# A change to a kernel

A Trainium2 kernel in Tile. Each change is traced through the code before it is run; then its result is given, and at the end why.

## The inputs

From the reference program:

~~~python
D_MODEL = 1024
BATCH = 1
SEQ = 1024
DEPTH = 1
CHUNK = 64
EPS = 1e-6
ATTN_HEAD_DIM = 64
ATTN_WIDTH = D_MODEL // 2
ATTN_HEADS = ATTN_WIDTH // ATTN_HEAD_DIM
LEFT_CHUNKS = 8
BAND = (LEFT_CHUNKS + 1) * CHUNK
REL_CLIP = 128
N_REL = 2 * REL_CLIP + 1
DN_HEAD_DIM = 128
DN_WIDTH = D_MODEL - ATTN_WIDTH
DN_HEADS = DN_WIDTH // DN_HEAD_DIM
CONV_WIDTH = 4
MIX_WIDTH = ATTN_WIDTH + DN_WIDTH
IN_PROJ_WIDTH = 3 * ATTN_WIDTH + 4 * DN_WIDTH + 2 * DN_HEADS
PEER_HEADS = 8
PEER_KEY_DIM = 256
PEER_HALF = PEER_KEY_DIM // 2
N_KEYS = 128
N_EXPERTS = N_KEYS * N_KEYS
PEER_TOPK = 16
PEER_BLOCK = 128
kernel_name = "hymba_chunkattn_gdn_peer_adaln"
~~~

The reference program's inputs, by name, type and shape:

~~~text
x: float32 [1, 1024, 1024]
c: float32 [1, 1024]
w_ada: float32 [1, 1024, 6144]
b_ada: float32 [1, 6144]
norm1_gain: float32 [1, 1024]
w_in: float32 [1, 1024, 3592]
attn_q_gain: float32 [1, 64]
attn_k_gain: float32 [1, 64]
attn_rel_bias: float32 [1, 8, 257]
attn_out_gain: float32 [1, 512]
dn_conv_w: float32 [1, 4, 1536]
dn_a_log: float32 [1, 4]
dn_dt_bias: float32 [1, 4]
dn_out_gain: float32 [1, 128]
w_out: float32 [1, 1024, 1024]
norm2_gain: float32 [1, 1024]
peer_w_query: float32 [1, 1024, 2048]
peer_query_gain: float32 [1, 256]
peer_sub_keys_1: float32 [1, 128, 128]
peer_sub_keys_2: float32 [1, 128, 128]
peer_expert_down: float32 [1, 16384, 1024]
peer_expert_up: float32 [1, 16384, 1024]
~~~

## The kernel

This version passes the check below.

~~~python
from contextlib import ExitStack
import numpy as np
import concourse.bass as bass
import concourse.tile as tile
from concourse import mybir
from concourse._compat import with_exitstack
import concourse._compat as _compat
def _quiet(msg, *args, **kwargs):
    pass
_compat.warn_once_per_call_stack = _quiet
try:
    bass.log.warn_once_per_call_stack = _quiet
except Exception:
    pass
F = mybir.dt.float32
BF = mybir.dt.float16
R = mybir.dt.float32r
I32 = mybir.dt.int32
U32 = mybir.dt.uint32
AF = mybir.ActivationFunctionType
OP = mybir.AluOpType
AX = mybir.AxisListType
PSUM = bass.MemoryType.PSUM
P = 128
D = 1024
S = 1024
NT = S // P
KD = D // P
AH, AD = 8, 64
DH, DD = 4, 128
PH, TOPK, NK = 8, 16, 128
NSLOT = PH * TOPK
EPS = 1e-6
BIG = 1e30
DENSE = (1, 2, 3, 4)
FRONT = {0: [('d', 0), ('u', 0)]}
LATE = [('d', 5), ('u', 5, 1), ('d', 6), ('u', 6, 1), ('d', 7), ('u', 7)]
SPARSE = tuple(t for t in range(NT) if t not in DENSE)
CT = len(DENSE)
T = CT * P
SCN = 4
NROW = 3
NMORE = 4
BANKS = {"P": 2, "D": 2, "M": 1, "O": 1}
RINGS = {'P': 4, 'D': 12, 'M': 4, 'O': 3, 'R': 2, 'G': 6}
XBUFS = {'P': 1, 'O': 1}
WBUFS = {'P': 4, 'O': 3}
STEP = 10000
PRI = {'P': -2000, 'D': -15000, 'M': -16000, 'O': -5000, 'R': 0, 'G': 5000, 'A': 60000, 'U': 59000, 'C': 2000000}
SPREAD = {('P', 0): 'PR', ('P', 1): 'PR', ('O', 6): 'ORR', ('D', 0): 'DDO'}
LAYOUT = 'acc more upp rawp wd dn hc gp'
DBUFS = dict(acc=1, more=NMORE, wd=SCN + 1, upp=SCN, hc=1, gp=3, dn=2, rawp=3)
FIRST = {'P': 1000, 'D': 1000, 'M': 1000, 'O': 1000, 'R': 1000, 'G': 1000}
NEARP = 3000
ADAP = 5000
SHIFT = {('P', 7): -4000, ('P', 5): 5000, ('R', 0): -5000, ('O', 0): -3000, ('O', 7): -13000, ('M', 5): -5000, ('D', 1): 2000, ('O', 6): 11000, ('P', 0): 5000, ('D', 3): -2000, ('R', 3): -3000, ('R', 4): -10000, ('D', 6): 3000, ('M', 4): 2000, ('D', 5): 5000, ('R', 6): 10000, ('G', 5): 1000, ('R', 1): -10000}
OLANE = {7: 'P'}
ONV = ''
SLOPE = {}
BANKS = dict(P=2,D=1,M=1,O=1,R=1)
GN = 2
GQ = 8
GT = mybir.dt.bfloat16 if GN == 3 else BF
GROUPS = [[0], [1, 2], [3, 4], [5, 6], [7]]
STARTS = [0, 16, 24] + [32 + 4 * k for k in range(5)] + [52 + k for k in range(8)]
LEVELS = (1, 2, 4, 8, 16, 32, 64)
def constants():
    i = np.arange(P)
    m, n = i[:, None], i[None, :]
    parts = [m == n, m <= n, m > n, np.where(n >= m, 0.0, -BIG)]
    for s in LEVELS:
        parts.append((m // (2 * s) == n // (2 * s)) & ((m // s) % 2 == 0) & ((n // s) % 2 == 1))
    parts.append(np.broadcast_to(np.arange(TOPK), (P, TOPK)))
    parts.append(np.broadcast_to(np.asarray(STARTS), (P, TOPK)))
    parts.append(np.ones((P, 1)))
    parts.append(np.broadcast_to(np.arange(P), (P, P)))
    return np.concatenate([np.asarray(x, np.float32) for x in parts], axis=1)
def lay_out(inp):
    g = {k: np.asarray(v) for k, v in inp.items()}
    o = {}
    o["x"] = g["x"][0]
    o["c"] = g["c"].reshape(KD, P).T
    o["w_ada"] = g["w_ada"][0].reshape(4, 2, P, 3, 4, 2, 256).transpose(3, 5, 0, 2, 1, 4, 6)
    o["b_ada"] = g["b_ada"][0].reshape(3, 4, 512).transpose(1, 0, 2)
    o["norm1_gain"] = g["norm1_gain"][0].reshape(KD, P).T
    w = g["w_in"][0]
    o["w_in"] = w[:, :3584].reshape(KD, P, 14, 256).transpose(2, 1, 0, 3)
    o["w_ab"] = w[:, 3584:].reshape(KD, P, 8).transpose(1, 0, 2)
    o["qk_gain"] = np.stack([np.tile(g["attn_q_gain"][0], 2), np.tile(g["attn_k_gain"][0], 2)], axis=1)
    rb = g["attn_rel_bias"][0]
    at = np.clip(np.arange(P)[:, None] + 128 - np.arange(256)[None, :], -128, 128) + 128
    o["attn_rel_bias"] = rb[:, at].transpose(1, 0, 2)
    o["far_bias"] = np.broadcast_to(rb[:, 256], (P, AH))
    o["mix_gain"] = np.concatenate([g["attn_out_gain"][0].reshape(4, P).T,
                                    np.broadcast_to(g["dn_out_gain"][0][:, None], (P, 4))], axis=1)
    o["dn_conv_w"] = g["dn_conv_w"][0].reshape(4, 12, P).transpose(2, 1, 0)
    o["dn_a_log"] = np.broadcast_to(g["dn_a_log"][0], (P, DH))
    o["dn_dt_bias"] = np.broadcast_to(g["dn_dt_bias"][0], (P, DH))
    o["w_out"] = g["w_out"][0].reshape(KD, P, 4, 256).transpose(2, 1, 0, 3)
    o["norm2_gain"] = g["norm2_gain"][0].reshape(KD, P).T
    o["peer_w_query"] = g["peer_w_query"][0].reshape(KD, P, 8, 256).transpose(2, 1, 0, 3)
    o["peer_query_gain"] = g["peer_query_gain"][0].reshape(2, P).T
    o["peer_sub_keys"] = np.stack([g["peer_sub_keys_1"][0].T, g["peer_sub_keys_2"][0].T], axis=1)
    o["peer_expert_down"] = g["peer_expert_down"][0]
    o["peer_expert_down_t"] = g["peer_expert_down"][0].reshape(NK, NK, KD, P).transpose(0, 3, 2, 1)
    o["peer_expert_up"] = g["peer_expert_up"][0]
    o["shape_consts"] = constants()
    return {k: np.ascontiguousarray(v) for k, v in o.items()}
@with_exitstack
def hybrid_layer(ctx, tc, a, out):
    nc = tc.nc
    V, A_, PE, G, SP = nc.vector, nc.scalar, nc.tensor, nc.gpsimd, nc.sync
    cpool = ctx.enter_context(tc.tile_pool(name="cpool", bufs=1))
    rows = ctx.enter_context(tc.tile_pool(name="rows", bufs=NROW))
    apool = ctx.enter_context(tc.tile_pool(name="apool", bufs=2))
    keep = ctx.enter_context(tc.tile_pool(name="keep", bufs=3))
    pyy = ctx.enter_context(tc.tile_pool(name="pyy", bufs=1, space=PSUM))
    fx = ctx.enter_context(ExitStack())
    pools_ = {}
    for n in "ROKMDP":
        pools_[n] = fx.enter_context(tc.tile_pool(name="lane" + n, bufs=1))
    fpool = pools_["K"]
    pools_["G"] = pools_["R"]
    banks = {n: fx.enter_context(tc.tile_pool(name="banks" + n, bufs=BANKS[n], space=PSUM)) for n in "ROMDP"}
    banks["G"] = banks["R"]
    cur = ["P"]
    spread, turn = [""], [0]
    where = {}
    def lane(name, base, f, *args, tile_=None):
        keep_ = cur[0], tc.cur_priority
        cur[0], tc.cur_priority = name, where.get((name, base), base)
        spread[0] = SPREAD.get((name, tile_), "")
        r = f(*args)
        where[name, base] = tc.cur_priority
        cur[0], tc.cur_priority = keep_
        spread[0] = ""
        return r
    def mm():
        tags = spread[0] or cur[0]
        turn[0] += 1
        return banks[tags[turn[0] % len(tags)]].tile([P, 512], F, name="mm", tag="mm")
    def lt(shape, dt, name, bufs, tag=None):
        return pools_[cur[0][0]].tile(list(shape), dt, name=name, tag=(tag or name) + cur[0], bufs=bufs)
    def rg(shape=(P, 512), dt=F):
        return lt(shape, dt, "rg", RINGS[cur[0]])
    def x4(name, shape=(P, D), dt=F):
        return lt(shape, dt, name, XBUFS[cur[0]], "x")
    def sm(n):
        return lt([P, n], F, f"s{n}", 4)
    def wtile(name):
        return lt([P, 4, 256], F, name, WBUFS[cur[0]], "w")
    rows_ = lambda t: slice(t * P, (t + 1) * P)
    def const(name, shape, pool=fpool, src=None):
        t = pool.tile(list(shape), F, name=name)
        SP.dma_start(t, a[name] if src is None else src)
        return t
    cT = const("c", [P, KD])
    g1T = const("norm1_gain", [P, KD])
    g2T = const("norm2_gain", [P, KD], pools_["O"])
    NL = len(LEVELS)
    kr = pools_["R"].tile([P, 2 * TOPK + 1 + P], F, name="kr")
    SP.dma_start(kr, a["shape_consts"][:, (4 + NL) * P:])
    ones_col = kr[:, 2 * TOPK:2 * TOPK + 1]
    ident = cpool.tile([P, P], F, name="ident")
    SP.dma_start(ident, a["shape_consts"][:, 0:P])
    sc = fpool.tile([P, KD], F, name="sc")
    A_.activation(sc, cT, AF.Silu)
    def load_w(name, n):
        ws = []
        for hf in range(2):
            w = wtile("w")
            SP.dma_start(w, a[name][n][:, 4 * hf:4 * hf + 4])
            ws += [w[:, k, :] for k in range(4)]
        return ws
    last = []
    def ada_bank(b):
        ps = mm()
        modr, bada = rg(), rg()
        for g in range(4):
            SP.dma_start(bada[32 * g:32 * g + 1], a["b_ada"][g:g + 1, b])
        for c in range(2):
            for kk in range(4):
                for k2 in range(2):
                    w = wtile("w")
                    last[:] = [SP.dma_start(w, a["w_ada"][b, c, kk][:, k2]).ins]
                    k = 2 * kk + k2
                    for q in range(4):
                        PE.matmul(ps[32 * q:32 * q + 1, c * 256:c * 256 + 256], sc[:, k:k + 1], w[:, q, :],
                                  start=(k == 0), stop=(k == KD - 1), skip_group_check=True)
        for q in range(4):
            r = slice(32 * q, 32 * q + 1)
            V.tensor_tensor(modr[r, :], ps[r, :], bada[r, :], OP.add)
        return modr
    def cols(dst, q0, modr, gain=None):
        for n in range(2):
            ps = mm()
            r = slice(32 * (q0 + n), 32 * (q0 + n) + 1)
            for j in range(4):
                PE.matmul(ps[:, j:j + 1], modr[r, j * P:(j + 1) * P], ones_col[r, :], start=True, stop=True,
                          skip_group_check=True)
            h = slice(4 * n, 4 * n + 4)
            if gain is None:
                V.tensor_copy(dst[:, h], ps[:, 0:4])
            else:
                V.scalar_tensor_tensor(dst[:, h], ps[:, 0:4], 1.0, gain[:, h], op0=OP.add, op1=OP.mult)
    sh1, a1 = (fpool.tile([P, KD], F, name=n) for n in ("sh1", "a1"))
    sh2, a2 = (pools_["O"].tile([P, KD], F, name=n) for n in ("sh2", "a2"))
    gated = tc.dram_tile([2, D], F, name="gated")
    modr = ada_bank(0)
    first_loads = last[0]
    cols(sh1, 0, modr)
    cols(a1, 2, modr, g1T)
    def store_row(dst, q0, modr):
        for n in range(2):
            r = slice(32 * (q0 + n), 32 * (q0 + n) + 1)
            SP.dma_start(gated[dst:dst + 1, n * 512:(n + 1) * 512], modr[r, :])
    def gate_row(dst, which, cs=slice(0, D)):
        SP.dma_start(dst, gated[which:which + 1, cs].to_broadcast([P, cs.stop - cs.start]))
        return dst
    def ada_rest():
        modr = ada_bank(1)
        store_row(0, 0, modr)
        cols(sh2, 2, modr)
        yield
        modr = ada_bank(2)
        cols(a2, 0, modr, g2T)
        store_row(1, 2, modr)
        yield
    kc = fpool.tile([P, (3 + NL) * P], F, name="kc")
    SP.dma_start(kc, a["shape_consts"][:, P:(4 + NL) * P])
    upto_m, after_m, causal = (kc[:, n * P:(n + 1) * P] for n in range(3))
    level = [kc[:, (3 + n) * P:(4 + n) * P] for n in range(NL)]
    tab16 = pools_["R"].tile([P, 2, TOPK], BF, name="tab16")
    iota_n = pools_["R"].tile([P, P, GQ], GT, name="iota_n")
    V.tensor_copy(iota_n, kr[:, 2 * TOPK + 1:][:, :, None].to_broadcast([P, P, GQ]))
    V.tensor_copy(tab16, kr[:, 0:2 * TOPK].rearrange("p (a b) -> p a b", a=2))
    ones_sq = fpool.tile([P, P], F, name="ones_sq")
    V.memset(ones_sq, 1.0)
    wab = const("w_ab", [P, KD, 8])
    qkg = const("qk_gain", [P, 2])
    V.tensor_scalar(qkg[:, 0:1], qkg[:, 0:1], AD ** -0.5, None, op0=OP.mult)
    neard = tc.dram_tile([P, AH, 256], F, name="neard")
    farb = const("far_bias", [P, AH])
    mixg = const("mix_gain", [P, KD])
    convw = const("dn_conv_w", [P, 12, 4])
    alog = const("dn_a_log", [P, DH])
    dtb = const("dn_dt_bias", [P, DH])
    qgain = const("peer_query_gain", [P, 2], pools_["O"])
    skT = const("peer_sub_keys", [P, 2, NK], pools_["O"])
    def near_bias():
        for p in range(4):
            near = rg((P, 2, 256))
            SP.dma_start(near, a["attn_rel_bias"][:, 2 * p:2 * p + 2])
            for h in range(2):
                V.tensor_scalar(near[:, h, :], near[:, h, :], farb[:, 2 * p + h:2 * p + h + 1], None, op0=OP.subtract)
            V.memset(near[0:64, :, 192:256], -BIG)
            SP.dma_start(neard[:, 2 * p:2 * p + 2], near)
            yield
    farm = fpool.tile([P, 384], F, name="farm")
    V.memset(farm, 0.0)
    V.memset(farm[64:128, 0:64], -BIG)
    na = fpool.tile([P, DH], F, name="na")
    A_.activation(na, alog, AF.Exp)
    V.tensor_scalar(na, na, -1.0, None, op0=OP.mult)
    def rsqrt(ss, n, scale):
        m, t = sm(n), sm(n)
        y = sm(n)
        V.tensor_scalar(m, ss, scale, EPS, op0=OP.mult, op1=OP.add)
        V.tensor_scalar(y.bitcast(I32), m.bitcast(I32), 1, None, op0=OP.logical_shift_right)
        V.tensor_scalar(y.bitcast(I32), y.bitcast(I32), -1.0, 1597463007.0, op0=OP.mult, op1=OP.add)
        for _ in range(3):
            V.scalar_tensor_tensor(t, y, -0.5, y, op0=OP.mult, op1=OP.mult)
            V.tensor_tensor(t, t, m, OP.mult)
            V.scalar_tensor_tensor(y, t, 1.5, y, op0=OP.add, op1=OP.mult)
        return y
    def b3(ap, n):
        return ap[:, :, None].to_broadcast([P, ap.shape[1], n])
    def v3(t, h):
        return t.rearrange("p (h d) -> p h d", h=h)
    def transpose4(src):
        ps = mm()
        for n in range(4):
            PE.transpose(ps[:, n * P:(n + 1) * P], src[:, n * P:(n + 1) * P], ident)
        return ps
    Sst = [fpool.tile([P, 512], F, name=f"state{n}") for n in range(2)]
    V.memset(Sst[0], 0.0)
    hist = fpool.tile([P, 12, 3], F, name="hist")
    V.memset(hist, 0.0)
    bgall = fpool.tile([P, NT, 8], F, name="bgall")
    ROUTE = {}
    x1d = tc.dram_tile([S, D], F, name="x1d")
    h2d = tc.dram_tile([S, D], F, name="h2d")
    h2Td = tc.dram_tile([CT, P, KD, P], F, name="h2Td")
    gd = tc.dram_tile([CT * 8, 2, P, 64, 16], F, name="gd")
    rec = tc.dram_tile([7, NT, P, 512], F, name="rec")
    QB, KB, VB, ZB, QA, KA, VA = range(7)
    def natural(hT, tiles, name, blk):
        ps = {t: mm() for t in tiles}
        for hf in range(2):
            w = load_w(name, 2 * blk + hf)
            for tt, t in enumerate(tiles):
                for k in range(KD):
                    PE.matmul(ps[t][:, hf * 256:hf * 256 + 256], hT[:, k, tt * P:(tt + 1) * P], w[k],
                              start=(k == 0), stop=(k == KD - 1), skip_group_check=True)
        return ps
    def transposed(hT, W, name, blk, n):
        per = 512 // W
        w = ps = None
        for c in range(n):
            if c % 2 == 0:
                w = load_w(name, (blk * n + c) // 2)
            if c % per == 0:
                ps = mm()
            for k in range(KD):
                PE.matmul(ps[:, (c % per) * W:(c % per + 1) * W], w[k][:, (c % 2) * P:(c % 2 + 1) * P], hT[:, k, :W],
                          start=(k == 0), stop=(k == KD - 1), skip_group_check=True)
            if c % per == per - 1:
                yield c - per + 1, per, ps
    def sumsq_heads(ps, h, ss=None):
        sq = rg()
        A_.activation(sq, ps, AF.Square)
        ss = sm(h) if ss is None else ss
        V.tensor_reduce(ss, v3(sq, h), AX.X, OP.add)
        return ss
    def norm_T(x, hT, tt, gain, shift):
        ss = sm(1)
        ss2 = sm(2)
        for q in range(2):
            junk = rg()
            A_.activation(junk, x[:, q * 512:(q + 1) * 512], AF.Square, accum_out=ss2[:, q:q + 1])
        V.tensor_tensor(ss, ss2[:, 0:1], ss2[:, 1:2], OP.add)
        r = rsqrt(ss, 1, 1.0 / D)
        xn = x
        A_.activation(xn, x, AF.Copy, scale=r)
        for q in range(2):
            ps = transpose4(xn[:, q * 512:(q + 1) * 512])
            for j in range(4):
                k = 4 * q + j
                A_.activation(hT[:, k, tt * P:(tt + 1) * P], ps[:, j * P:(j + 1) * P], AF.Identity,
                              bias=shift[:, k:k + 1], scale=gain[:, k:k + 1])
    def project(tiles):
        n = len(tiles)
        W = n * P
        hT = lt([P, KD, 256], F, "hT", 1)
        for tt, t in enumerate(tiles):
            x = x4("x")
            SP.dma_start(x, a["x"][rows_(t)])
            norm_T(x, hT, tt, a1, sh1)
            yield
        for tt, t in enumerate(tiles):
            ps = mm()
            for k in range(KD):
                PE.matmul(ps[:, 0:8], hT[:, k, tt * P:(tt + 1) * P], wab[:, k, :], start=(k == 0),
                          stop=(k == KD - 1))
            bg = bgall[:, t, :]
            e = sm(8)
            t8 = sm(8)
            v4 = sm(4)
            V.tensor_copy(bg[:, 0:4], ps[:, 0:4])
            V.tensor_tensor(bg[:, 4:8], ps[:, 4:8], dtb, OP.add)
            V.scalar_tensor_tensor(t8, bg, -1.0, bg, op0=OP.mult, op1=OP.min)
            A_.activation(e, t8, AF.Exp)
            V.tensor_scalar(v4, bg[:, 0:4], 0.0, None, op0=OP.min)
            A_.activation(v4, v4, AF.Exp)
            V.tensor_scalar(t8[:, 0:4], e[:, 0:4], 1.0, None, op0=OP.add)
            V.tensor_scalar(t8[:, 4:8], e[:, 4:8], 2.0, None, op0=OP.add)
            V.reciprocal(t8, t8)
            V.tensor_tensor(bg[:, 0:4], v4, t8[:, 0:4], OP.mult)
            z, z2, acc = sm(4), sm(4), sm(4)
            V.tensor_tensor(z, e[:, 4:8], t8[:, 4:8], OP.mult)
            V.tensor_tensor(z2, z, z, OP.mult)
            V.tensor_scalar(acc, z2, 1.0 / 17, None, op0=OP.mult)
            for m in (15, 13, 11, 9, 7, 5, 3):
                V.scalar_tensor_tensor(acc, acc, 1.0 / m, z2, op0=OP.add, op1=OP.mult)
            V.scalar_tensor_tensor(acc, acc, 1.0, z, op0=OP.add, op1=OP.mult)
            V.tensor_scalar(v4, bg[:, 4:8], 0.0, None, op0=OP.max)
            V.scalar_tensor_tensor(acc, acc, 2.0, v4, op0=OP.mult, op1=OP.add)
            V.tensor_tensor(bg[:, 4:8], acc, na, OP.mult)
            yield
        for blk in range(3):
            cvs = []
            for c0, per, ps in transposed(hT, W, "w_in", 3 + blk, 4):
                raw = lt([P, 524], F, "raw", 2)
                raw = raw[:, :per * (W + 3)].rearrange("p (a b) -> p a b", a=per)
                ch = slice(blk * 4 + c0, blk * 4 + c0 + per)
                V.tensor_copy(raw[:, :, 0:3], hist[:, ch, :])
                A_.activation(raw[:, :, 3:3 + W], v3(ps, per), AF.Copy)
                V.tensor_copy(hist[:, ch, :], raw[:, :, W:W + 3])
                for cc in range(per):
                    ch = blk * 4 + c0 + cc
                    cv = lt([P, 256], F, "cv", 4)
                    A_.activation(cv[:, :W], raw[:, cc, 0:W], AF.Copy, scale=convw[:, ch, 0:1])
                    for j in range(1, 4):
                        V.scalar_tensor_tensor(cv[:, :W], raw[:, cc, j:j + W], convw[:, ch, j:j + 1], cv[:, :W],
                                               op0=OP.mult, op1=OP.add)
                    A_.activation(cv[:, :W], cv[:, :W], AF.Silu)
                    cvs.append(cv)
                yield
            os_, ss = [], sm(4 * n)
            for tt, t in enumerate(tiles):
                ps = mm()
                for cc in range(4):
                    PE.transpose(ps[:, cc * P:(cc + 1) * P], cvs[cc][:, tt * P:(tt + 1) * P], ident)
                o = rg()
                if blk < 2:
                    A_.activation(o, ps, AF.Copy)
                    sumsq_heads(o, DH, ss[:, 4 * tt:4 * tt + 4])
                    os_.append(o)
                else:
                    V.tensor_tensor(v3(o, DH), v3(ps, DH), b3(bgall[:, t, 0:4], DD), OP.mult)
                    SP.dma_start(rec[VB, t], o)
                yield
            if blk < 2:
                r = rsqrt(ss, 4 * n, 1.0)
                if blk == 0:
                    V.tensor_scalar(r, r, DD ** -0.5, None, op0=OP.mult)
                for tt, t in enumerate(tiles):
                    o = os_[tt]
                    V.tensor_tensor(v3(o, DH), v3(o, DH), b3(r[:, 4 * tt:4 * tt + 4], DD), OP.mult)
                    SP.dma_start(rec[(QB, KB)[blk], t], o)
                yield
        for blk in range(3):
            ps_ = natural(hT, tiles, "w_in", blk)
            if blk < 2:
                qs_, ss = [], sm(8 * n)
                for tt, t in enumerate(tiles):
                    qs_.append(rg())
                    A_.activation(qs_[tt], ps_[t], AF.Copy)
                    sumsq_heads(qs_[tt], AH, ss[:, 8 * tt:8 * tt + 8])
                r = rsqrt(ss, 8 * n, 1.0 / AD)
                yield
            ps_ = [ps_.pop(t) for t in tiles] if blk == 2 else None
            for tt, t in enumerate(tiles):
                if blk == 2:
                    d = rg()
                    A_.activation(d, ps_[tt], AF.Copy)
                else:
                    qn = qs_[tt]
                    V.tensor_tensor(v3(qn, AH), v3(qn, AH), b3(r[:, 8 * tt:8 * tt + 8], AD), OP.mult)
                    pt = transpose4(qn)
                    d = qn
                    A_.activation(d, pt, AF.Copy, scale=qkg[:, blk:blk + 1])
                SP.dma_start(rec[(QA, KA, VA)[blk], t], d)
                yield
        ps_ = natural(hT, tiles, "w_in", 6)
        for tt, t in enumerate(tiles):
            zs = rg()
            A_.activation(zs, ps_[t], AF.Silu)
            SP.dma_start(rec[ZB, t], zs)
            yield
    def attention(t, mixT):
        m0 = max(0, 4 - t)
        nk = 5 - m0
        oa = rg()
        for p in range(4):
            cs = slice(p * P, (p + 1) * P)
            kv = lt([P, 11, P], F, "kv", 1)
            SP.dma_start(kv[:, 0, :], rec[QA, t][:, cs])
            for n, kind in ((1, KA), (6, VA)):
                SP.dma_start(kv[:, n + m0:n + 5, :],
                             rec[kind, t - 4 + m0:t + 1, :, cs].rearrange("m p c -> p m c"))
            near = lt([P, 2, 256], F, "near", 1)
            SP.dma_start(near, neard[:, 2 * p:2 * p + 2])
            ss_, rs = [], sm(2)
            for hh in range(2):
                hp = slice(hh * 64, hh * 64 + 64)
                s = lt([P, 640], F, "sx", 2)
                init = BIG
                for lo, hi, bias in ((m0, 3, farm[:, min(m0, 2) * P:]), (max(m0, 3), 5, near[:, hh, (max(m0, 3) - 3) * P:])):
                    if lo >= hi:
                        continue
                    ps = mm()
                    for m in range(lo, hi):
                        PE.matmul(ps[:, (m - lo) * P:(m - lo + 1) * P], kv[hp, 0, :], kv[hp, 1 + m, :], start=True,
                                  stop=True, skip_group_check=True)
                    mf = sm(1)
                    V.tensor_tensor_reduce(s[:, lo * P:hi * P], ps[:, :(hi - lo) * P], bias, -1.0, init, OP.add,
                                           OP.min, accum_out=mf)
                    init = mf
                A_.activation(s[:, m0 * P:], s[:, m0 * P:], AF.Exp, bias=mf, scale=-1.0, accum_out=rs[:, hh:hh + 1])
                ss_.append(s)
            yield
            blocks = [(hh, m) for hh in range(2) for m in range(m0, 5)]
            PT = {}
            for b0 in range(0, len(blocks), 4):
                part = blocks[b0:b0 + 4]
                pt = mm()
                for n, (hh, m) in enumerate(part):
                    PE.transpose(pt[:, n * P:(n + 1) * P], ss_[hh][:, m * P:(m + 1) * P], ident)
                d = rg()
                A_.activation(d[:, :len(part) * P], pt[:, :len(part) * P], AF.Copy)
                for n, bm in enumerate(part):
                    PT[bm] = d[:, n * P:(n + 1) * P]
            po = mm()
            for hh in range(2):
                for m in range(m0, 5):
                    PE.matmul(po[:, hh * 64:hh * 64 + 64], PT[hh, m], kv[:, 6 + m, hh * 64:hh * 64 + 64],
                              start=(m == m0), stop=(m == 4), skip_group_check=True)
            V.reciprocal(rs, rs)
            V.tensor_tensor(v3(oa[:, cs], 2), v3(po[:, 0:P], 2), b3(rs, AD), OP.mult)
            yield
        junk = rg()
        ss = sm(1)
        A_.activation(junk, oa, AF.Square, accum_out=ss)
        r = rsqrt(ss, 1, 1.0 / 512)
        A_.activation(oa, oa, AF.Copy, scale=r)
        ps = transpose4(oa)
        for j in range(4):
            A_.activation(mixT[:, j, :], ps[:, j * P:(j + 1) * P], AF.Copy, scale=mixg[:, j:j + 1])
        yield
    def heads(f):
        ps = mm()
        for h in range(DH):
            f(ps[:, h * P:(h + 1) * P], slice(h * P, (h + 1) * P))
        return ps
    def copy(ps, scale=1.0):
        d = rg()
        A_.activation(d, ps, AF.Copy, scale=scale)
        return d
    def mul(eng, d, s, w):
        eng.tensor_tensor(v3(d, DH), v3(s, DH), w, OP.mult)
    def tri(ap):
        return ap[:, None, :].to_broadcast([P, DH, P])
    def delta(t, mixT):
        bg = bgall[:, t, :]
        beta, g = bg[:, 0:4], bg[:, 4:8]
        S0, S1 = Sst[t % 2], Sst[(t + 1) % 2]
        qn, kn, vb = rg(), rg(), rg()
        for d, kind in ((kn, KB), (qn, QB), (vb, VB)):
            SP.dma_start(d, rec[kind, t])
        ug = rg()
        V.tensor_tensor(v3(ug, DH), tri(upto_m), b3(g, P), OP.mult)
        ps = mm()
        for n, lhs in enumerate((upto_m, after_m, ones_sq)):
            PE.matmul(ps[:, 4 * n:4 * n + 4], lhs, g, start=True, stop=True, skip_group_check=True)
        e3 = lt([P, 12], F, "e3", 2)
        A_.activation(e3, ps[:, 0:12], AF.Exp)
        ps = mm()
        PE.matmul(ps, after_m, ug, start=True, stop=True)
        dec = ug
        V.tensor_tensor(v3(dec, DH), v3(ps, DH), tri(causal), OP.add)
        A_.activation(dec, dec, AF.Exp)
        kb = rg()
        mul(V, kb, kn, b3(beta, DD))
        kT = copy(transpose4(kn))
        kbT = copy(transpose4(kb))
        yield
        LT = rg()
        ps = heads(lambda o, h: PE.matmul(o, kT[:, h], kbT[:, h], start=True, stop=True, skip_group_check=True))
        V.tensor_tensor(LT, ps, dec, OP.mult)
        U = rg()
        V.tensor_tensor(v3(U, DH), v3(LT, DH), tri(level[0]), OP.mult)
        V.scalar_tensor_tensor(v3(U, DH), v3(U, DH), -1.0, tri(ident), op0=OP.mult, op1=OP.add)
        T_ = copy(transpose4(U))
        yield
        AT = rg()
        side = iter(delta_side(kb, qn, kn, e3, kT, AT, dec))
        for n in range(1, NL):
            C = rg()
            V.tensor_tensor(v3(C, DH), v3(LT, DH), tri(level[n]), OP.mult)
            Xm = copy(heads(lambda o, h: PE.matmul(o, C[:, h], T_[:, h], start=True, stop=True,
                                                   skip_group_check=True)))
            next(side, None)
            if n < NL - 1:
                p2 = heads(lambda o, h: PE.matmul(o, U[:, h], Xm[:, h], start=True, stop=True,
                                                  skip_group_check=True))
                V.tensor_tensor(T_, T_, p2, OP.subtract)
            p3 = heads(lambda o, h: PE.matmul(o, Xm[:, h], U[:, h], start=True, stop=True, skip_group_check=True))
            V.tensor_tensor(U, U, p3, OP.subtract)
            yield
        qgT = QG.pop()
        wT = copy(heads(lambda o, h: PE.matmul(o, kb[:, h], U[:, h], start=True, stop=True,
                                               skip_group_check=True)), scale=-1.0)
        def f(o, h):
            PE.matmul(o, U[:, h], vb[:, h], start=True, stop=False, skip_group_check=True)
            PE.matmul(o, wT[:, h], S0[:, h], start=False, stop=True, skip_group_check=True)
        vn = copy(heads(f))
        yield
        zs = rg()
        SP.dma_start(zs, rec[ZB, t])
        pk = heads(lambda o, h: PE.matmul(o, kn[:, h], vn[:, h], start=True, stop=True, skip_group_check=True))
        for h in range(DH):
            hs = slice(h * P, (h + 1) * P)
            V.scalar_tensor_tensor(S1[:, hs], S0[:, hs], e3[:, 8 + h:9 + h], pk[:, hs], op0=OP.mult, op1=OP.add)
        def f(o, h):
            PE.matmul(o, qgT[:, h], S0[:, h], start=True, stop=False, skip_group_check=True)
            PE.matmul(o, AT[:, h], vn[:, h], start=False, stop=True, skip_group_check=True)
        ps = heads(f)
        ob = copy(ps)
        ss = sumsq_heads(ob, DH)
        r = rsqrt(ss, DH, 1.0 / DD)
        V.tensor_tensor(v3(ob, DH), v3(ob, DH), b3(r, DD), OP.mult)
        V.tensor_tensor(ob, ob, zs, OP.mult)
        yield
        ps = transpose4(ob)
        A_.activation(mixT[:, 4:8, :], v3(ps, 4), AF.Copy, scale=mixg[:, 4:5])
        yield
    QG = []
    def scale4(d, w):
        for h in range(DH):
            hs = slice(h * P, (h + 1) * P)
            A_.activation(d[:, hs], d[:, hs], AF.Copy, scale=w[:, h:h + 1])
    def delta_side(kb, qn, kn, e3, kT, AT, dec):
        qT = copy(transpose4(qn))
        ps = heads(lambda o, h: PE.matmul(o, kT[:, h], qT[:, h], start=True, stop=True, skip_group_check=True))
        V.tensor_tensor(AT, ps, dec, OP.mult)
        yield
        scale4(qn, e3[:, 0:4])
        yield
        QG.append(copy(transpose4(qn)))
        yield
        scale4(kb, e3[:, 0:4])
        yield
        scale4(kn, e3[:, 4:8])
        yield
    def output(t, mixT):
        x = x4("x1")
        SP.dma_start(x, a["x"][rows_(t)])
        for nb in range(2):
            ps = natural(mixT, [t], "w_out", nb)[t]
            cs = slice(nb * 512, (nb + 1) * 512)
            tmp = rg()
            gate_row(tmp, 0, cs)
            V.tensor_tensor(tmp, ps, tmp, OP.mult)
            V.tensor_tensor(x[:, cs], x[:, cs], tmp, OP.add)
            yield
        h2T = lt([P, KD, P], F, "h2T", 1, "h2T" if cur[0] == "O" else "hT")
        SP.dma_start(x1d[rows_(t)], x)
        norm_T(x, h2T, 0, a2, sh2)
        yield
        if t in DENSE:
            SP.dma_start(h2Td[DENSE.index(t)], h2T)
        else:
            h2 = x4("h2")
            for q in range(2):
                ps = mm()
                for j in range(4):
                    PE.transpose(ps[:, j * P:(j + 1) * P], h2T[:, 4 * q + j, :], ident)
                A_.activation(h2[:, q * 512:(q + 1) * 512], ps, AF.Copy)
            SP.dma_start(h2d[rows_(t)], h2)
        yield
        nb = 2 if cur[0] == "O" else 1
        v12 = lt([P, 16, TOPK], F, "v12", nb)
        i12 = lt([P, 16, TOPK], U32, "i12", nb)
        ssq = lt([P, PH], F, "ssq", nb)
        for blk in range(4):
            (_, _, ps), = transposed(h2T, P, "peer_w_query", blk, 4)
            q, sq = rg(), rg()
            A_.activation(sq, ps, AF.Square)
            for c in range(2):
                A_.activation(q.rearrange("p (a c n) -> p c a n", c=2, n=P)[:, c],
                              ps.rearrange("p (a c n) -> p c a n", c=2, n=P)[:, c], AF.Copy, scale=qgain[:, c:c + 1])
            yield
            pq = mm()
            for cc in range(4):
                PE.matmul(pq[:, cc // 2:cc // 2 + 1], sq[:, cc * P:(cc + 1) * P], ones_col, start=(cc % 2 == 0),
                          stop=(cc % 2 == 1), skip_group_check=True)
            V.tensor_copy(ssq[:, 2 * blk:2 * blk + 2], pq[:, 0:2])
            ps = mm()
            for cc in range(4):
                PE.matmul(ps[:, cc * P:(cc + 1) * P], q[:, cc * P:(cc + 1) * P], skT[:, cc % 2, :], start=True, stop=True,
                          skip_group_check=True)
            sc_ = copy(ps)
            for cc in range(4):
                top16(sc_[:, cc * P:(cc + 1) * P], P, v12[:, 4 * blk + cc, :], i12[:, 4 * blk + cc, :])
                yield
        TOP[t] = v12, i12, ssq
    def top16(src, width, vals, idx):
        wk = lt([P, P], F, "wk", 2)
        V.max(vals[:, 0:8], src)
        V.max_index(idx[:, 0:8], vals[:, 0:8], src)
        V.match_replace(wk[:, :width], vals[:, 0:8], src, -3e38)
        V.max(vals[:, 8:16], wk[:, :width])
        V.max_index(idx[:, 8:16], vals[:, 8:16], wk[:, :width])
    TOP = {}
    def choose(t):
        v12, i12, ssq = TOP.pop(t)
        NC_ = 60
        v1 = v12.rearrange("p (h c) k -> p h c k", c=2)[:, :, 0, :]
        v2 = v12.rearrange("p (h c) k -> p h c k", c=2)[:, :, 1, :]
        cand = rg((P, 512))[:, :PH * NC_].rearrange("p (h n) -> p h n", h=PH)
        for c0, a0, na_, nb in ((0, 0, 1, 16), (16, 1, 2, 8), (32, 3, 5, 4), (52, 8, 8, 1)):
            V.tensor_tensor(cand[:, :, c0:c0 + na_ * nb].rearrange("p h (a b) -> p h a b", b=nb),
                            v1[:, :, a0:a0 + na_, None].to_broadcast([P, PH, na_, nb]),
                            v2[:, :, None, 0:nb].to_broadcast([P, PH, na_, nb]), OP.add)
        tv = lt([P, PH, TOPK], F, "tv", 1)
        pos = lt([P, PH, TOPK], U32, "pos", 1)
        yield
        for h in range(PH):
            top16(cand[:, h, :], NC_, tv[:, h, :], pos[:, h, :])
            if h % 2:
                yield
        i16 = lt([P, 16, TOPK], BF, "i16", 1)
        V.tensor_copy(i16, i12)
        i16 = i16.rearrange("p (h c) k -> p h c k", c=2)
        d1 = lt([P, PH, TOPK], BF, "d1", 1)
        V.tensor_copy(d1[:, :, 0:1], i16[:, :, 0, 0:1])
        V.tensor_tensor(d1[:, :, 1:], i16[:, :, 0, 1:], i16[:, :, 0, 0:TOPK - 1], OP.subtract)
        pf, pb, m7, m3, b_ = (lt([P, PH, TOPK], BF, n, 1) for n in ("pf", "pb", "m7", "m3", "b_"))
        pw = lt([P, PH, TOPK], U32, "pw", 1)
        V.tensor_copy(pf, pos)
        V.tensor_scalar(pw, pos, 7, None, op0=OP.bitwise_and)
        V.tensor_copy(m7, pw)
        V.tensor_scalar(pw, pos, 3, None, op0=OP.bitwise_and)
        V.tensor_copy(m3, pw)
        V.scalar_tensor_tensor(b_, pf, 16.0, pf, op0=OP.is_lt, op1=OP.mult)
        V.scalar_tensor_tensor(pb, pf, 16.0, m7, op0=OP.is_ge, op1=OP.mult)
        V.tensor_tensor(b_, b_, pb, OP.add)
        V.tensor_tensor(m7, m3, m7, OP.subtract)
        V.scalar_tensor_tensor(pb, pf, 32.0, m7, op0=OP.is_ge, op1=OP.mult)
        V.tensor_tensor(b_, b_, pb, OP.add)
        V.scalar_tensor_tensor(pb, pf, 52.0, m3, op0=OP.is_ge, op1=OP.mult)
        V.tensor_tensor(b_, b_, pb, OP.subtract)
        yield
        e12 = lt([P, 2, PH, TOPK], F, "e12", 2)
        full = [P, PH, TOPK, TOPK]
        for half in range(2):
            for h4 in (slice(0, 4), slice(4, 8)):
                oh = rg((P, 1024), BF).rearrange("p (h s k) -> p h s k", h=4, s=TOPK)
                src, tb, op = (pf, tab16[:, 1], OP.is_ge) if half == 0 else (b_, tab16[:, 0], OP.is_equal)
                V.tensor_tensor(oh.rearrange("p h s k -> p (h s) k"),
                                src[:, h4].rearrange("p h s -> p (h s)")[:, :, None].to_broadcast([P, 64, TOPK]),
                                tb[:, None, :].to_broadcast([P, 64, TOPK]), op)
                for h in range(4):
                    w = d1[:, h4.start + h] if half == 0 else i16[:, h4.start + h, 1]
                    V.tensor_tensor(oh[:, h], oh[:, h], w[:, None, :].to_broadcast([P, TOPK, TOPK]), OP.mult)
                o3 = oh.rearrange("p h s k -> p (h s) k")
                V.tensor_tensor(o3[:, :, 0:8], o3[:, :, 0:8], o3[:, :, 8:16], OP.add)
                V.tensor_tensor(o3[:, :, 0:4], o3[:, :, 0:4], o3[:, :, 4:8], OP.add)
                V.tensor_tensor(o3[:, :, 0:2], o3[:, :, 0:2], o3[:, :, 2:4], OP.add)
                V.tensor_tensor(e12[:, half, h4].rearrange("p h s -> p (h s)")[:, :, None], o3[:, :, 0:1],
                                o3[:, :, 1:2], OP.add)
            yield
        r = rsqrt(ssq, PH, 1.0 / 256)
        if t in SPARSE:
            gt = keep.tile([P, PH, TOPK], F, name="gt", tag="gt")
        else:
            gt = lt([P, PH, TOPK], F, "gd", 2)
        V.tensor_tensor(gt, tv, tv[:, :, 0:1].to_broadcast([P, PH, TOPK]), OP.subtract)
        V.tensor_tensor(gt, gt, b3(r, TOPK), OP.mult)
        A_.activation(gt, gt, AF.Exp)
        gs = sm(8)
        V.tensor_reduce(gs, gt, AX.X, OP.add)
        V.reciprocal(gs, gs)
        V.tensor_tensor(gt, gt, b3(gs, TOPK), OP.mult)
        if t in DENSE:
            GATE[t] = e12, gt
            return
        idf = keep.tile([P, PH, TOPK], F, name="idf", tag="idf")
        V.scalar_tensor_tensor(idf, e12[:, 0], 128.0, e12[:, 1], op0=OP.mult, op1=OP.add)
        idx = keep.tile([P, NSLOT], I32, name="idx", tag="idx")
        V.tensor_copy(idx, idf.rearrange("p h s -> p (h s)"))
        ROUTE[t] = (idx, idf.rearrange("p h s -> p (h s)"), gt.rearrange("p h s -> p (h s)"))
        yield
    GATE = {}
    def gates_dense(t):
        e12, gt = GATE.pop(t)
        ps = mm()
        for n, src in enumerate((e12[:, 0], e12[:, 1], gt)):
            PE.transpose(ps[:, n * P:(n + 1) * P], src.rearrange("p h s -> p (h s)"), ident)
        tr = rg()
        V.tensor_copy(tr[:, 0:P], ps[:, 2 * P:3 * P])
        parts = lt([P, 2 + GN, P], GT, "gparts", 1)
        V.tensor_copy(parts[:, 0:2, :], ps[:, 0:2 * P].rearrange("p (a b) -> p a b", a=2))
        for n in range(GN):
            if GT == BF and n == 0:
                V.tensor_scalar(tr[:, 0:P], tr[:, 0:P], 16384.0, None, op0=OP.mult)
            V.tensor_copy(parts[:, 2 + n, :], tr[:, 0:P])
            if n < GN - 1:
                V.tensor_tensor(tr[:, 0:P], tr[:, 0:P], parts[:, 2 + n, :], OP.subtract)
        for blk in range(8):
            stg = lt([P, P, 16], F, "stg", 1)
            for q in range(16 // GQ):
                n0 = blk * 16 + q * GQ
                def spread_(src):
                    return parts[:, src, None, n0:n0 + GQ].to_broadcast([P, P, GQ])
                def hot():
                    return rg((P, P * GQ), GT).rearrange("p (i n) -> p i n", n=GQ)
                oh1, oh2 = hot(), hot()
                V.tensor_tensor(oh1, iota_n, spread_(0), OP.is_equal)
                V.tensor_tensor(oh2, iota_n, spread_(1), OP.is_equal)
                w = [hot() for _ in range(GN - 1)] + [oh2]
                for n in range(GN):
                    V.tensor_tensor(w[n], oh2, spread_(2 + n), OP.mult)
                for h in range(GQ // 4):
                    ps = mm()
                    for j in range(4):
                        for n in range(GN):
                            PE.matmul(ps[:, j * P:(j + 1) * P], w[n][:, :, 4 * h + j], oh1[:, :, 4 * h + j],
                                      start=(n == 0), stop=(n == GN - 1), skip_group_check=True)
                    c0 = GQ * q + 4 * h
                    A_.activation(stg[:, :, c0:c0 + 4], ps.rearrange("p (n i) -> p i n", i=P), AF.Copy,
                                  scale=2.0 ** -14 if GT == BF else 1.0)
                yield
            for hf in range(2):
                SP.dma_start(gd[DENSE.index(t) * 8 + blk, hf], stg[:, hf * 64:hf * 64 + 64, :])
    NR = 2
    Z = cpool.tile([P, 2, 4, NR, 32], F, name="Z")
    V.memset(Z, 0.0)
    pools = [rows] * NROW
    def row_tile(name):
        pools.append(pools.pop(0))
        return pools[-1].tile([P, D], F, name=name, tag="row")
    def down(t):
        idx, idf, gt = ROUTE[t]
        h2 = apool.tile([P, D], F, name="h2a", tag="xa", bufs=1)
        SP.dma_start(h2, h2d[rows_(t)])
        act = apool.tile([P, NSLOT], F, name="act", tag="act", bufs=2)
        for j in range(NSLOT):
            r = row_tile("row")
            G.indirect_dma_start(out=r, out_offset=None, in_=a["peer_expert_down"],
                                 in_offset=bass.IndirectOffsetOnAxis(ap=idx[:, j:j + 1], axis=0))
            V.tensor_tensor_reduce(r, r, h2, 1.0, 0.0, OP.mult, OP.add, accum_out=act[:, j:j + 1])
            yield
        A_.activation(act, act, AF.Gelu)
        V.tensor_tensor(act, act, gt, OP.mult)
        ps = pyy.tile([P, D], F, name="ytr", tag="y")
        PE.transpose(ps[:, 0:P], act, ident)
        PE.transpose(ps[:, P:2 * P], idf, ident)
        wT = apool.tile([P, P], F, name="wTr", tag="wTr", bufs=2)
        V.tensor_copy(wT, ps[:, 0:P])
        idxT = apool.tile([P, P], I32, name="idxT", tag="idxT", bufs=2)
        V.tensor_copy(idxT, ps[:, P:2 * P])
        ROUTE[t] = (wT, idxT)
        yield
    def diag(zb, rb):
        z = Z[:, zb]
        return bass.AP(tensor=z.tensor, offset=z.offset + rb * NR, ap=[list(z.ap[0]), [NR * 32, 4], [33, NR]])
    def up(t):
        wT, idxT = ROUTE.pop(t)
        y = pyy.tile([P, D], F, name="y", tag="y")
        for rb in range(32 // NR):
            zb = rb % 2
            V.memset(diag(zb, (rb - 2) % (32 // NR)), 0.0)
            V.tensor_copy(diag(zb, rb), wT.rearrange("p (g r) -> p g r", g=4)[:, :, rb * NR:(rb + 1) * NR])
            for r in range(NR):
                for g in range(4):
                    n = g * 32 + rb * NR + r
                    row = row_tile("row")
                    G.indirect_dma_start(out=row, out_offset=None, in_=a["peer_expert_up"],
                                         in_offset=bass.IndirectOffsetOnAxis(ap=idxT[:, n:n + 1], axis=0))
                    for c in range(2):
                        PE.matmul(y[32 * g:32 * g + 32, c * 512:(c + 1) * 512], Z[:, zb, g, r, :],
                                  row[:, c * 512:(c + 1) * 512], start=(rb == 0 and r == 0),
                                  stop=(rb == 32 // NR - 1 and r == NR - 1), skip_group_check=True)
                    yield
        x1 = row_tile("x1a")
        SP.dma_start(x1, x1d[rows_(t)])
        g2 = gate_row(row_tile("g2a"), 1)
        for c in range(2):
            cs = slice(c * 512, (c + 1) * 512)
            V.tensor_tensor(g2[:, cs], y[:, cs], g2[:, cs], OP.mult)
            V.tensor_tensor(x1[:, cs], x1[:, cs], g2[:, cs], OP.add)
        SP.dma_start(out[rows_(t)], x1)
        yield
    def dense():
        cx = ExitStack()
        dp = {}
        for n in LAYOUT.split():
            if n.startswith("pad"):
                V.memset(cx.enter_context(tc.tile_pool(name="pad", bufs=1)).tile([P, int(n[3:])], F, name="pad")[:, 0:1], 0.0)
                continue
            dp[n] = cx.enter_context(tc.tile_pool(name=n, bufs=DBUFS[n]))
        acc, wd, upp, hc, gp, dn, rawp = (dp[n] for n in ("acc", "wd", "upp", "hc", "gp", "dn", "rawp"))
        pools.extend([dp["more"]] * NMORE)
        pyc = cx.enter_context(tc.tile_pool(name="pyc", bufs=4, space=PSUM))
        pat = cx.enter_context(tc.tile_pool(name="pat", bufs=2, space=PSUM))
        yield
        hhi = hc.tile([P, KD, T], R, name="hhi")
        hlo = hc.tile([P, KD, T], R, name="hlo")
        for n in range(CT):
            ts_ = slice(n * P, (n + 1) * P)
            raw = rawp.tile([P, KD, P], F, name="hraw", tag="raw")
            SP.dma_start(raw, h2Td[n])
            A_.activation(hhi[:, :, ts_], raw, AF.Copy)
            V.tensor_tensor(hlo[:, :, ts_], raw, hhi[:, :, ts_].bitcast(F), OP.subtract)
        yacc = acc.tile([P, CT, D], F, name="yacc")
        def split(pool, tag, src, shape):
            x = rawp.tile(shape, F, name="raw" + tag, tag="raw")
            SP.dma_start(x, src)
            hi = pool.tile(shape, R, name=tag + "hi", tag=tag + "hi")
            lo = pool.tile(shape, R, name=tag + "lo", tag=tag + "lo")
            A_.activation(hi, x, AF.Copy)
            V.tensor_tensor(lo, x, hi.bitcast(F), OP.subtract)
            return hi, lo
        for s in range(NK // SCN):
            if s % 2 == 0:
                hf, i0 = divmod(s * SCN, 64)
                gt = []
                for q in range(2):
                    gt.append(gp.tile([P, CT * 4, 2 * SCN, 16], F, name="g", tag="g"))
                    SP.dma_start(gt[q], gd[q * CT * 4:(q + 1) * CT * 4, hf, :, i0:i0 + 2 * SCN, :].rearrange("b p i n -> p b i n"))
            W, U = [], []
            for c in range(SCN):
                e = s * SCN + c
                dhi, dlo = split(dn, "d", a["peer_expert_down_t"][e], [P, KD, P])
                ps = pat.tile([P, T], F, name="at", tag="at")
                n = 0
                for l, r in ((dhi, hhi), (dhi, hlo), (dlo, hhi)):
                    for k in range(KD):
                        PE.matmul(ps, l[:, k, :], r[:, k, :], start=(n == 0), stop=(n == 3 * KD - 1))
                        n += 1
                g = wd.tile([P, T], F, name="gl", tag="gl", bufs=2)
                A_.activation(g, ps, AF.Gelu)
                for q in range(2):
                    gq = g[:, q * T // 2:(q + 1) * T // 2].rearrange("p (b n) -> p b n", n=16)
                    V.tensor_tensor(gq, gq, gt[q][:, :, (s % 2) * SCN + c, :], OP.mult)
                whi = wd.tile([P, T], R, name="whi", tag="whi")
                wlo = wd.tile([P, T], R, name="wlo", tag="wlo")
                A_.activation(whi, g, AF.Copy)
                V.tensor_tensor(wlo, g, whi.bitcast(F), OP.subtract)
                W.append((whi, wlo))
                U.append(split(upp, "u", a["peer_expert_up"][e * P:(e + 1) * P, :], [P, D]))
                yield
            for n in range(CT):
                ts_ = slice(n * P, (n + 1) * P)
                for hf in range(2):
                    cs = slice(hf * 512, (hf + 1) * 512)
                    ps = pyc.tile([P, 512], F, name="yc", tag="yc")
                    m = 0
                    for (whi, wlo), (uhi, ulo) in zip(W, U):
                        for l, r in ((whi, uhi), (whi, ulo), (wlo, uhi)):
                            PE.matmul(ps, l[:, ts_], r[:, cs], start=(m == 0), stop=(m == 3 * SCN - 1))
                            m += 1
                    if s == 0:
                        A_.activation(yacc[:, n, cs], ps, AF.Copy)
                    else:
                        V.tensor_tensor(yacc[:, n, cs], yacc[:, n, cs], ps, OP.add)
                yield
        g2 = gate_row(row_tile("g2c"), 1)
        for n in range(CT):
            t = DENSE[n]
            x1 = row_tile("x1c")
            SP.dma_start(x1, x1d[rows_(t)])
            V.tensor_tensor(yacc[:, n, :], yacc[:, n, :], g2, OP.mult)
            V.tensor_tensor(x1, x1, yacc[:, n, :], OP.add)
            SP.dma_start(out[rows_(t)], x1)
        cx.close()
    def run(gen):
        for _ in gen:
            pass
    def experts(seq):
        live = []
        for kind, t, *more in seq:
            if kind == "d":
                live.append(["A", t * STEP + PRI["A"], next, down(t)])
            else:
                live.append(["A", t * STEP + PRI["U"] + 500, next, up(t)])
            if more:
                continue
            while live:
                for item in list(live):
                    if lane(*item, live) is live:
                        live.remove(item)
    def when(name, t):
        return max(FIRST.get(name, 1000), t * SLOPE.get(name, STEP) + PRI[name] + SHIFT.get((name, t), 0))
    tc.cur_priority = 0
    for n, g in enumerate(GROUPS):
        lane("P", when("P", g[0]), run, project(g), tile_=g[0])
        if n == 0:
            with tc.issue_after(first_loads):
                lane("M", NEARP, run, near_bias())
            lane("P", ADAP, run, ada_rest())
        for t in g:
            mixT = pools_["O"].tile([P, KD, P], F, name="mixT", tag="mixT", bufs=2)
            lane("D", when("D", t), run, delta(t, mixT), tile_=t)
            lane("M", when("M", t), run, attention(t, mixT), tile_=t)
            with tc.issue_after(first_loads) if t == 0 else ExitStack():
                lane(OLANE.get(t, "O"), when("O", t), run, output(t, mixT), tile_=t)
            lane("R", when("R", t), run, choose(t), tile_=t)
            if t in DENSE:
                lane("G", when("G", t), run, gates_dense(t), tile_=t)
            experts(FRONT.get(t, ()))
    fx.close()
    d_ = dense()
    lane("C", PRI["C"], next, d_)
    experts(LATE)
    lane("C", PRI["C"], run, d_)
def kernel(**inputs):
    import concourse.bacc as _bacc
    from concourse.bass_utils import run_bass_kernel_spmd as _run
    arrays = {f"in_{k}_dram": v for k, v in lay_out(inputs).items()}
    nc = _bacc.Bacc("TRN2", target_bir_lowering=False, num_devices=1)
    a = {k[3:-5]: nc.dram_tensor(k, v.shape, mybir.dt.from_np(v.dtype), kind="ExternalInput").ap()
         for k, v in arrays.items()}
    out = nc.dram_tensor("out_0_dram", (S, D), F, kind="ExternalOutput").ap()
    with tile.TileContext(nc, schedule_with_timeline_sim=True) as tc:
        hybrid_layer(tc, a, out)
    r = _run(nc, [arrays], core_ids=[0])
    return np.asarray(r.results[0]["out_0_dram"]).reshape(1, S, D)
~~~

## The check

Each version is built for the chip and then run in the instruction-level simulator with its race detector on. The run must end, and the outputs must be finite and agree with the reference within bounds. A version can fail by a data race, a semaphore race, a deadlock, NaN or inf, wrong values, a read of memory that it has not written, or a refusal by the build. The simulator fills memory that was never written with NaN and refuses most reads of bytes that still belong to an earlier tile. Tile gives a tile its slot at its first write; tiles of one tag take their slots in the order in which the code first writes them, while other ready work may be reordered; a deadlock over slots is found when the kernel is built.

## Change 1, to the kernel above

~~~diff
--- before.py
+++ after.py
@@ -114,7 +114,6 @@
     rows = ctx.enter_context(tc.tile_pool(name="rows", bufs=NROW))
     apool = ctx.enter_context(tc.tile_pool(name="apool", bufs=2))
     keep = ctx.enter_context(tc.tile_pool(name="keep", bufs=3))
-    pyy = ctx.enter_context(tc.tile_pool(name="pyy", bufs=1, space=PSUM))
     fx = ctx.enter_context(ExitStack())
     pools_ = {}
     for n in "ROKMDP":
@@ -794,9 +793,6 @@
                 yield
             for hf in range(2):
                 SP.dma_start(gd[DENSE.index(t) * 8 + blk, hf], stg[:, hf * 64:hf * 64 + 64, :])
-    NR = 2
-    Z = cpool.tile([P, 2, 4, NR, 32], F, name="Z")
-    V.memset(Z, 0.0)
     pools = [rows] * NROW
     def row_tile(name):
         pools.append(pools.pop(0))
@@ -814,36 +810,20 @@
             yield
         A_.activation(act, act, AF.Gelu)
         V.tensor_tensor(act, act, gt, OP.mult)
-        ps = pyy.tile([P, D], F, name="ytr", tag="y")
-        PE.transpose(ps[:, 0:P], act, ident)
-        PE.transpose(ps[:, P:2 * P], idf, ident)
-        wT = apool.tile([P, P], F, name="wTr", tag="wTr", bufs=2)
-        V.tensor_copy(wT, ps[:, 0:P])
-        idxT = apool.tile([P, P], I32, name="idxT", tag="idxT", bufs=2)
-        V.tensor_copy(idxT, ps[:, P:2 * P])
-        ROUTE[t] = (wT, idxT)
-        yield
-    def diag(zb, rb):
-        z = Z[:, zb]
-        return bass.AP(tensor=z.tensor, offset=z.offset + rb * NR, ap=[list(z.ap[0]), [NR * 32, 4], [33, NR]])
+        ROUTE[t] = (idx, act)
+        yield
     def up(t):
-        wT, idxT = ROUTE.pop(t)
-        y = pyy.tile([P, D], F, name="y", tag="y")
-        for rb in range(32 // NR):
-            zb = rb % 2
-            V.memset(diag(zb, (rb - 2) % (32 // NR)), 0.0)
-            V.tensor_copy(diag(zb, rb), wT.rearrange("p (g r) -> p g r", g=4)[:, :, rb * NR:(rb + 1) * NR])
-            for r in range(NR):
-                for g in range(4):
-                    n = g * 32 + rb * NR + r
-                    row = row_tile("row")
-                    G.indirect_dma_start(out=row, out_offset=None, in_=a["peer_expert_up"],
-                                         in_offset=bass.IndirectOffsetOnAxis(ap=idxT[:, n:n + 1], axis=0))
-                    for c in range(2):
-                        PE.matmul(y[32 * g:32 * g + 32, c * 512:(c + 1) * 512], Z[:, zb, g, r, :],
-                                  row[:, c * 512:(c + 1) * 512], start=(rb == 0 and r == 0),
-                                  stop=(rb == 32 // NR - 1 and r == NR - 1), skip_group_check=True)
-                    yield
+        idx, w = ROUTE.pop(t)
+        y = apool.tile([P, D], F, name="y", tag="xa", bufs=1)
+        for j in range(NSLOT):
+            row = row_tile("row")
+            G.indirect_dma_start(out=row, out_offset=None, in_=a["peer_expert_up"],
+                                 in_offset=bass.IndirectOffsetOnAxis(ap=idx[:, j:j + 1], axis=0))
+            if j == 0:
+                V.tensor_scalar(y, row, w[:, 0:1], None, op0=OP.mult)
+            else:
+                V.scalar_tensor_tensor(y, row, w[:, j:j + 1], y, op0=OP.mult, op1=OP.add)
+            yield
         x1 = row_tile("x1a")
         SP.dma_start(x1, x1d[rows_(t)])
         g2 = gate_row(row_tile("g2a"), 1)
~~~

### Trace

1. The hunks, in order.
- Hunk 1 removes the PSUM pool `pyy` (tag "y", a [128, 1024] fp32 tile, two banks).
- Hunk 2 removes `NR`, the tile `Z` in `cpool` and its `V.memset`.
- Hunk 3, in `down`: removes the two transposes, `wT` and `idxT`; stores `ROUTE[t] = (idx, act)`. It removes `diag`.
- Hunk 3, in `up`: `y` moves from PSUM to `apool`, tag "xa", `bufs=1`. The matmul loop becomes 128 gathers into "row" tiles with one VectorE multiply-add each, indexed by `idx` and weighted by `act`.

2. Dangling names. `pyy` was used only for `ytr` and `y`; `Z` and `NR`, apart from the lines that set them up, only in `diag` and `up`; `diag` only in `up`. All these uses are gone. `idf` is still unpacked in `down` and left unread. PSUM use only shrinks. SBUF loses `Z`, `wTr` and `idxT`, and `y` has the same 4096 bytes per partition as `h2a` in "xa". Nothing here refuses.

3. Operands and values. `y` and `row` are fp32 SBUF tiles from partition 0, and `w[:, j:j + 1]` is a [128, 1] fp32 pointer scalar in SBUF. At j = 0, `V.tensor_scalar(y, row, w[:, 0:1], ...)` writes all of `y` before j = 1 reads it. At j = 64, partition p gathers expert `idx[p, 64]` and scales it by `act[p, 64]`. At j = 127 the sum is the sum over j of `act[p, j] * up[idx[p, j]]`, the same sum the old matmuls formed for token p. `act` is complete after the gelu and the product with `gt`, under the tile that `up` receives as `w`. The arithmetic is right.

4. The new sharing. Tag "xa" now holds two kinds of tile in one slot:
`h2 = apool.tile([P, D], F, name="h2a", tag="xa", bufs=1)`, written by `SP.dma_start(h2, h2d[rows_(t)])` and read by all 128 `tensor_tensor_reduce` steps of `down`;
`y = apool.tile([P, D], F, name="y", tag="xa", bufs=1)`, written at j = 0 of `up` and read up to `V.tensor_tensor(g2[:, cs], y[:, cs], g2[:, cs], OP.mult)`.
Is there a point at which both must be alive?

5. `experts` by hand. An entry with a third element sets `more`, so `continue` leaves it in `live` to run in turn with the next entry.
- `FRONT[0]`: `down(0)` alone, then `up(0)` alone. `h2a(0)` has its last read at j = 127, then `y(0)` takes the slot. The order is serial and closes.
- `LATE`: `down(5)` alone. Then `('u', 5, 1)` joins `('d', 6)`, so `live = [up(5), down(6)]`. Then `[up(6), down(7)]`, then `up(7)` alone.
- Round 0 of the pair (5, 6): `up(5)` gathers a row, writes `y(5)`, yields. `down(6)` writes `h2a(6)`, gathers a row, reduces, yields.
In "xa" the first writes come in the order `h2a(5)`, `y(5)`, `h2a(6)`. `h2a(6)` gets the slot only when `y(5)` is released, after the last lines of `up(5)`. So no reduce of `down(6)` can run before `up(5)` ends.

6. Can `up(5)` finish while `down(6)` stands still? That rests on the row tiles, which both draw from `row_tile`. `pools` starts as three `rows`. `lane("C", PRI["C"], next, d_)` runs `pools.extend([dp["more"]] * NMORE)` before `experts(LATE)`, giving the list [rows ×3, more ×4]. Each call rotates it by one, so call k of the late phase takes position k mod 7: 0 to 2 are `rows` (3 slots, `NROW`), 3 to 6 are `more` (4 slots, `NMORE`). `down(5)` makes 128 calls, k = 0 to 127, and 128 mod 7 = 2.

7. The pair, call by call (U for `up(5)`, D for `down(6)`):
- k = 128, position 2: U0, `rows`
- k = 129, position 3: D0, `more`
- k = 130, position 4: U1, `more`
- k = 131, position 5: D1, `more`
- k = 132, position 6: U2, `more`
- k = 133, position 0: D2, `rows`
- k = 134: U3, `rows`; k = 135: D3, `rows`
- k = 136: U4, `more`; k = 137: D4, `more`; k = 138: U5, `more`; k = 139: D5, `more`
- k = 140: U6, `rows`; k = 141: D6, `rows`; k = 142: U7, `rows`.

8. Slots in `rows`. A D row is first written by its gather, `G.indirect_dma_start(out=r, ...)`, which needs only `idx(6)` and a slot. Its only reader is `V.tensor_tensor_reduce(r, r, h2, ...)`, which needs `h2a(6)`, so it is held until `up(5)` ends. Tiles of one tag are first written in code order, so a later U row cannot pass an earlier D row in the same pool. The order in `rows` is U0, D2, U3, D3, U6, D6, U7. U0 and U3 are consumed and freed. D2 and D3 hold two slots, U6 uses the third and frees it, D6 takes it. U7 finds all three slots held by D2, D3 and D6.

9. The cycle. U7's gather needs a `rows` slot; that slot needs the reduce on D2; the reduce needs `h2a(6)`; `h2a(6)` needs the "xa" slot; the slot needs the release of `y(5)`; that release needs U7's multiply-add and the 120 after it. `more` fills as well: D0, D1, D4 and D5 hold its four slots, and the next U row there, U8 at k = 144, follows D7 at k = 143, which has no slot. Priorities do not change this, as the first-write order within a tag is fixed, and seven slots cannot hold 128 stalled D rows. The old `y` lay in `pyy`, so `h2a(6)` needed only the release of `h2a(5)`; the removed pool is what kept the two apart.

10. Longer lifetimes elsewhere. `idx` in `keep` (`bufs=3`) now lives until `up` ends. `idx(0)`, `idx(5)` and `idx(6)` take the three slots; `idx(7)` needs `up(0)` to finish. `up(0)` depends on tile 0 and on `gated` from `ada_rest`, not on tile 7, so it ends. `act` has `bufs=2`: `act(5)` and `act(6)` are alive together, and `act(7)` follows the release of `act(5)`. Both rings suffice.

11. Removed orderings. The waits through the "y" tag of `pyy` and on `Z` guarded only tiles that no longer exist. The chain on `y` is a read after write on one tile, which Tile tracks from the tile's accesses.

12. Weighing. Names, operands, space and values hold, and tile 0 runs cleanly. The one fault is the cycle of step 9 between "xa" and the row slots, first in the interleaved pair `up(5)` and `down(6)`. It follows from code order and slot counts, so it is there on every schedule, and a deadlock over slots is found at build time, before any simulation. The forecast is a deadlock reported by the build.

Verdict before the run: it deadlocks (chance of passing: 4 in 100).

### Result

The version deadlocked.

~~~text
DeadlockException: Deadlock detected!
Tile h2a_16559 (needed by I-16560, InstDMACopy from kernel.py::803) is waiting for a slot of tag 'xa' of pool 'apool' (bufs=1); all of that tag's slots are held by y_16553.
Tile row_16632 (needed by I-16635, InstDMACopy from kernel.py::807) is waiting for a slot of tag 'row' (without tag= or offset=, a tile's tag is its name) of pool 'more' (bufs=4); all of that tag's slots are held by row_16562, row_16572, row_16602, row_16612.
Tile row_16627 (needed by I-16630, InstDMACopy from kernel.py::820) is waiting for a slot of tag 'row' (without tag= or offset=, a tile's tag is its name) of pool 'rows' (bufs=3); all of that tag's slots are held by row_16582, row_16592, row_16622.
If the tiles on a line above must be live at the same time, raise bufs= for their tag or give some of them another tag.
  line 967, in kernel: with tile.TileContext(nc, schedule_with_timeline_sim=True) as tc:
~~~

## Trying a fix

Step 9 found this cycle: h2a_16559 is `h2a(6)`, kept out of 'xa' by y_16553, which is `y(5)`. Row_16627, the gather at line 820, is U7, behind D2, D3 and D6: row_16582, row_16592, row_16622. Row_16632 is D7. A separate tag for `y` is needed.

~~~diff
--- before.py
+++ after.py
@@ -815,5 +815,5 @@
     def up(t):
         idx, w = ROUTE.pop(t)
-        y = apool.tile([P, D], F, name="y", tag="xa", bufs=1)
+        y = apool.tile([P, D], F, name="y", tag="y", bufs=1)
         for j in range(NSLOT):
             row = row_tile("row")
~~~

With its own tag, `y(5)` no longer blocks `h2a(6)`, so the D rows are reduced and freed; one slot suffices because each `up` ends before the next begins. The new slot costs 4096 bytes per partition, exactly what `Z` (2048), `wTr` (1024) and `idxT` (1024) gave back. The remaining risk is the longer life of `idx(0)`, which delays `idx(7)` but closes no cycle, since `up(0)` depends on tile 0 and on `gated` from `ada_rest`, not on tile 7. A pass is likely. Chance of passing: 93 in 100.

The patched version passed the check.

The run confirms that a tag of its own for `y` removes the deadlock, and that values, SBUF space and the `idx` and `act` rings pass the check; the patched version was not run on a chip. The patch cures the fault and keeps the whole change, adding no order. It gives up the sharing of one slot, 4096 bytes per partition. A separate tag was not the only way out, as the try says: the message also offers a larger `bufs=`, and by the slot count two slots for "xa" would hold `y(5)` and `h2a(6)` together for the same bytes, though that was not run. It does not show whether `idx(7)` was in fact delayed.

## Why change 1 failed

The rule that decides the case comes from the slot count and from the order of first writes within a tag: two tiles that must be live together cannot share a tag with `bufs=1`. In the kernel before the change `y` lay in `pyy`, so `h2a` waited only for the previous `h2a`, and the reduces of `down` could free their rows while `up` was still running.

On a chip. The build stops while the instructions are being ordered, so no program exists and nothing reaches a chip.

The trace in hindsight. Step 9 decided it, on the rotation count of steps 6 to 8, and those steps hold. The message shows the same picture of three holders, four holders and one waiting row in each pool. It names tiles by id, so their pairing with the numbered rows follows from the code order and is not stated. The patched version differs only in the tag of `y`, and its pass bears out step 3 on values and step 10 on the `idx` and `act` rings in the simulator.

To carry over. When a tile is moved into an existing tag, check whether more tiles of that tag must be live at once than `bufs` allows, for instance because the generators that use the tag are interleaved. Then count the slots of any ring both draw from, to see whether the stalled side can fill it.
